# A change to a kernel

A Trainium2 kernel in raw Bass for eight cores. Each change is traced through the code before it is run; then its result is given, and at the end why.

## The inputs

From the reference program:

~~~python
D_MODEL = 1024
BATCH = 1
SEQ = 1024
DEPTH = 1
CHUNK = 64
MEM_LEN = 256
Q_BLOCK = 128
FOX_HEADS = 8
FOX_HEAD_DIM = 64
FOX_WIDTH = FOX_HEADS * FOX_HEAD_DIM
FORGET_BIAS = 2.0
SSM_GROUP = 16
SSM_WIDTH = 512
SSM_GROUPS = SSM_WIDTH // SSM_GROUP
SSM_STATE = 64
DT_MIN = 1e-3
DT_MAX = 1e-1
CA_HEADS = 8
CA_HEAD_DIM = 64
CA_WIDTH = CA_HEADS * CA_HEAD_DIM
CA_LEFT_CHUNKS = 8
CA_BAND = (CA_LEFT_CHUNKS + 1) * CHUNK
REL_MIN = -(CHUNK - 1)
REL_MAX = 4 * CHUNK
N_REL = REL_MAX - REL_MIN + 1
N_BRANCH = 3
XA_HEADS = 4
XA_HEAD_DIM = D_MODEL // XA_HEADS
D_FF = 2816
CONV_WIDTH = 3
DN_ALPHA = (2 * DEPTH) ** 0.25
DN_BETA = (8 * DEPTH) ** -0.25
LN_EPS = 1e-5
NEG_INF = -1e30
_SPLITS = (FOX_WIDTH, FOX_WIDTH, FOX_WIDTH, FOX_HEADS, SSM_WIDTH,
           CA_WIDTH, CA_WIDTH, CA_WIDTH, D_MODEL, D_MODEL, D_MODEL)
N_IN = sum(_SPLITS)
kernel_name = "hybrid_fox_s5_chunkattn_deepnorm"
~~~

The reference program's inputs, by name, type and shape, before any split over the cores:

~~~text
x: float32 [1, 1024, 1024]
mem: float32 [1, 256, 1024]
w_in: float32 [1, 1024, 6664]
b_in: float32 [1, 6664]
ssm_lambda_re: float32 [1, 32, 64]
ssm_lambda_im: float32 [1, 32, 64]
ssm_log_dt: float32 [1, 32]
ssm_b_re: float32 [1, 32, 64, 16]
ssm_b_im: float32 [1, 32, 64, 16]
ssm_c_re: float32 [1, 32, 16, 64]
ssm_c_im: float32 [1, 32, 16, 64]
ssm_d: float32 [1, 512]
ca_rel_bias: float32 [1, 8, 320]
w_fox_o: float32 [1, 512, 1024]
w_ssm_glu: float32 [1, 512, 2048]
w_ca_o: float32 [1, 512, 1024]
w_o: float32 [1, 1024, 1024]
xa_wq: float32 [1, 1024, 1024]
xa_wkv: float32 [1, 1024, 2048]
xa_wo: float32 [1, 1024, 1024]
ffn_w_up: float32 [1, 1024, 5632]
ffn_conv_w: float32 [1, 3, 2816]
ffn_conv_b: float32 [1, 2816]
ffn_w_down: float32 [1, 2816, 1024]
ln_g: float32 [1, 3, 1024]
ln_b: float32 [1, 3, 1024]
~~~

## The kernel

This version passes the check below. Parts that the changes do not touch are left out, as marked.

~~~python
from contextlib import ExitStack
import concourse.bass as bass
from concourse import mybir
F32 = mybir.dt.float32
F32R = mybir.dt.float32r
BF16 = mybir.dt.bfloat16
ALU = mybir.AluOpType
ACT = mybir.ActivationFunctionType
AXX = mybir.AxisListType.X
CORES = 8
P = 128
D = 1024
S = 1024
KD = D // P
HALF = 512
HD = 64
HEADS = 8
PAIRS = HEADS // 2
QN = S // CORES
HALO = 2
OWN = QN + HALO
NX = S + HALO
PRIOR = NX - OWN
NPB = PRIOR // P
K0 = HALO
CA0 = NX - OWN - 8 * 64 - 64 + HALO
CAK = NX - CA0
CAQ = 640
CAH = 576
MEM = 256
XH_HEADS = 4
FF_TILES = 22
ALPHA = 2.0 ** 0.25
LN_EPS = 1e-5
DOUBLED = 2.0
EPS = (DOUBLED * DOUBLED * LN_EPS, LN_EPS)
NEG = -1e30
LOWEST = -3.0e38
TWO_PI = 6.283185307179586
RND = 12582912.0
PI_A = 6.28125
PI_B = 1014.0 / 2 ** 19
PI_C = TWO_PI - PI_A - PI_B
ST = 16
NPRM = 17
VN = 132
PC = 4 * 256
STAGES = (("su", 2), ("fk", 2), ("fv", 2), ("ck", 2), ("cv", 2), ("fq", 2), ("cq", 2), ("gs", 4),
# ... lines 49 to 55 left out
NA = SLOT0["fq"]
RAW_A = 2
RING = 4
PAIR_LIST = []
# ... lines 60 to 70 left out
PAIR_PIECE = {m: pcs for m, (_, _, pcs) in enumerate(PAIR_LIST)}
STAGE_PAIRS = {n: [m for m, (s, _, _) in enumerate(PAIR_LIST) if s == n] for n, _ in STAGES[5:]}
SLOT_END = {q // 2: m for m, pcs in PAIR_PIECE.items() for q in pcs}
LO_POOL = [2, 3]
def ring_place(q):
    return q % RING
def lo_count(q):
    return sum((k in LO_POOL) == (q in LO_POOL) for k in range(q + 1))
EXTRA_HOMES = ((8, PAIR0["km"] - 1), (9, PAIR0["km"] - 1), (10, PAIR0["km"] - 1), (11, PAIR0["km"] - 1),
               (12, PAIR0["vl"]), (13, PAIR0["xo"]))
def homes():
    place, gate = {n: n % RAW_A for n in range(NA)}, {}
    free = [(-1, b) for b in range(8)] + sorted((m, b) for b, m in EXTRA_HOMES)
    for n in range(NA, N_SLOTS):
        gate[n], place[n] = free.pop(0)
        free = sorted(free + [(SLOT_END[n], place[n])])
    return place, gate
HOME, HOME_GATE = homes()
def pair_bank(m):
    name, j, _ = PAIR_LIST[m]
    if name == "vl":
        return 2
    if name in ("up", "down"):
        return 4 + (m - PAIR0["up"]) % 4
    return 4 + m % 2
PAIR_BANK = [pair_bank(m) for m in range(len(PAIR_LIST))]
PAIR_BEFORE = [max((k for k in range(m) if PAIR_BANK[k] == PAIR_BANK[m]), default=None)
               for m in range(len(PAIR_LIST))]
ACT_EMPTIES = ("fq", "cq", "gs", "gate", "km", "vm", "vl", "xq")
def emptied_count(m):
    act = PAIR_LIST[m][0] in ACT_EMPTIES
    return sum((PAIR_LIST[k][0] in ACT_EMPTIES) == act for k in range(m + 1))
T_BANK = (2, 6)
X_BANK, XT_BANK, XV_BANK = (0, 1, 4, 5, 6), (7, 6), (0, 1)
CK_CHUNK = CAK // 2
BLOCKS = []
# ... lines 107 to 113 left out
    BLOCKS += [(SLOT0["ck"] + _s, "ck", 2 * _s + f, c) for f in range(2) for c in range(2)]
for _s in range(2):
    BLOCKS += [(SLOT0["cv"] + _s, "cv", _s, b) for b in range(6)]
FIRST = {}
for _j, (_s, _, _, _) in enumerate(BLOCKS):
    FIRST.setdefault(_s, _j)
N_BLOCKS = len(BLOCKS)
EARLY_BLOCKS = 2
SCAN_LAG = 3
TABLE_GROUPS = ST // 2
TURN_AFTER = {FIRST[SLOT0["fk"] + 1] + _h: range(4 * _h, 4 * _h + 4) for _h in range(2)}
G_AFTER = {}
for _t, _b in enumerate([1, 1, 2, 2, 3, 3] + [4, 4, 5, 6, 7, 8, 9, 10, 10, 11]):
    G_AFTER.setdefault(FIRST[SLOT0["fk"] + 1] + _b, []).append(_t)
assert FIRST[SLOT0["fv"]] == FIRST[SLOT0["fk"] + 1] + 4
SCAN_AFTER = {FIRST[SLOT0["fv"] + 1] + 4 + 5 * k // 4: k for k in range(ST + SCAN_LAG)}
UNITS = [("fox", -1)] + [("fox", h) for h in range(HEADS)] + [("ca", -1)] + [("ca", h) for h in range(HEADS)]
N_UNITS = len(UNITS)
FIRST_FILL = STAGE_PAIRS["gs"][0]
_fill = STAGE_PAIRS["gs"][1:] + STAGE_PAIRS["glu"] + STAGE_PAIRS["gate"] + STAGE_PAIRS["foxo"][:2]
FILL_COUNT = (N_UNITS - 1) * [1] + [4]
assert len(FILL_COUNT) == N_UNITS and sum(FILL_COUNT) == len(_fill)
FILL = [_fill[sum(FILL_COUNT[:u]):sum(FILL_COUNT[:u + 1])] for u in range(N_UNITS)]
B_COL = {"fk": 0, "ck": 4, "fv": 8, "cv": 12, "su": 16, "fq": 20, "cq": 24, "gate": 28}
N_SMALL = 15
EXP_STEP, SIN_STEP = 4, 15
def gate_tile(m):
    stage, j, _ = PAIR_LIST[m]
    return KD + 2 * j if stage == "gs" or j >= 4 else 2 * j
def unit_width(u):
    kind, h = UNITS[u]
    return S if kind == "fox" else CAH if h < 0 else CAQ
def turns(u):
    kind, h = UNITS[u]
    if kind == "fox":
        cols = [(P * b, b) for b in range(8)]
    elif h < 0:
        cols = [(0, 0)] + [(64 + P * b, b + 1) for b in range(4)]
    else:
        cols = [(P * b, b) for b in range(5)]
    return [cols[:4], cols[4:]]
def hybrid_layer(nc, xT, x_own, memT, w_slots, w_ff, b_ff, b_cols, su_bias, valid_u, valid_k, fox_halo_mask,
                 ca_mask, ca_halo_mask, halo_on, g_row, b_row, back_count, lam_re, lam_im, log_dt, b_re, b_im, c_re, c_im,
                 ssm_d, rel, rel_halo, conv, ln_cols, cum_scratch, out):
    with ExitStack() as ctx:
        sem = lambda name: ctx.enter_context(nc.semaphore(name))
        base, KB = 16512, 1024
        def at(name, kb, cols, dt=F32):
            return nc.alloc_sbuf_tensor_at(name, [P, cols], dt, offset=base + int(kb * KB))
        XH, XL = at("XH", 0, KD * NX, F32R), at("XL", 32.25, KD * NX, F32R)
        WH, WL = at("WH", 80.5, RING * PC, F32R), at("WL", 96.5, RING * PC, F32R)
        KTF, VF = at("KTF", 112.5, PAIRS * S), at("VF", 128.5, 8 * HALF)
        KTC, VC = at("KTC", 144.5, PAIRS * CAK), at("VC", 155.5, 6 * HALF)
        VT = at("VT", 167.5, ST * 2 * VN)
        XRAW = at("XRAW", 112.5, KD * NX)
        TT_ = at("TT", 120.5, ST * 2 * P)
        DBL = at("DBL", 128.5, 2 * ST * 64)
        BTMP = at("BTMP", 136.5, 256)
        TJ = at("TJ", 128.5, ST * 2 * P)
        BRAW, CRAW, BBAR = at("BRAW", 167.5, 512), at("CRAW", 169.5, 512), at("BBAR", 171.5, 512)
        FFB, FFE = at("FFB", 173.5, S), at("FFE", 177.5, S)
        UTOK = at("UTOK", 144.5, NPB * HALF)
        WFFH, WFFL = at("WFFH", 159, KD * P, F32R), at("WFFL", 163, KD * P, F32R)
        MG_ = at("MAGS", 159, ST * P)
        R12 = at("R12", 159, 2 * ST * 2 * NPB)
        ZZ = at("ZZ", 161, 2 * ST * NPB)
        SS = at("SS", 162.5, 2 * ST * NPB)
        HT_ = at("HORNER", 164, 2 * ST * NPB)
        IDN, ONES = at("IDN", 184, P), at("ONES", 184.5, P)
        IDB, CMB = at("IDB", 185, P, BF16), at("CMB", 185.25, P, BF16)
        BC, WARM = at("BC", 185.5, 52), at("WARM", 185.71875, 1)
        CONV, LNC = at("CONV", 185.75, FF_TILES * 4), at("LNC", 186.125, 4 * KD)
        DC = at("DC", 186.375, 8)
        MX = at("MX", 186.5, 8)
        UOWN = at("UOWN", 186.5625, PAIRS * OWN)
        PRM = at("PRM", 188.625, ST * NPRM)
        SP = at("SP", 189.75, 24 * ST)
        BT, CT = at("BT", 191.25, 4 * 256), at("CT", 195.25, ST * 64)
        BP = at("BP", 199.25, 2 * 512)
        GT = at("GT", 203.25, 2 * 448)
        VK8 = at("VK8", 203.25, S)
        VROW, SUB = at("VROW", 203.25, PRIOR), at("SUB", 191.25, HALF)
        BACKN = at("BACKN", 167, P)
        WFF = at("WFF", 207.25, 64)
        T4, YG = at("T4", 199.25, 4 * OWN), at("YG", 201.3125, 4 * OWN)
        P4, HH = at("P4", 203.375, 4 * OWN), at("HH", 205.4375, 4 * OWN)
        RAWS = [at(f"RAW{b}", kb, 2048) for b, kb in enumerate(
            (64.5, 72.5, 80.5, 96.5, 88.5, 104.5, 0, 8, 175.75, 189, 133.5, 141.5, 167.5, 16))]
        SB = at("SB", 16, 2 * S)
        MB = at("MB", 24, 2 * S)
        PT = at("PT", 32, 2 * 8 * OWN)
        SBH, MBH = at("SBH", 40.25, S), at("MBH", 44.25, S)
        HT = at("HT", 48.25, 2 * P)
        GATES = at("GATES", 49.5, 24 * OWN)
        TG = at("TG", 62, 2 * 2 * OWN)
        QF, QC = at("QF", 175.75, PAIRS * OWN), at("QC", 177.8125, PAIRS * OWN)
        OF, OC = at("OF", 179.875, PAIRS * OWN), at("OC", 181.9375, PAIRS * OWN)
        XRES = at("XRES", 201.25, KD * OWN)
        QBD = {"fox": at("QBDF", 205.3125, 64), "ca": at("QBDC", 205.5625, 64)}
        CAM, CAMH = at("CAM", 193, CAQ), at("CAMH", 195.5, CAH)
        MGD = at("MGD", 112.5, KD * OWN)
        RT, SQ = at("RT", 125, KD * OWN), at("SQ", 129.25, KD * OWN)
        MRAW = at("MRAW", 167.5, KD * MEM)
        KM, VM = at("KM", 157.5, KD * MEM), at("VM", 16, 2 * D)
        QX, OXP = at("QX", 24.25, KD * OWN), at("OXP", 28.5, KD * OWN)
        SX, PTX = at("SX", 57, XH_HEADS * MEM), at("PTX", 39, 2 * 2 * OWN)
        MXX = at("MXX", 56, 4 * (XH_HEADS + 1))
        SXH, HTX = at("SXH", 41.25, MEM), at("HTX", 42.25, 2 * 8)
        QBX = at("QBX", 42.5, 64)
        XF = at("XF", 44.5, KD * OWN)
        LNT = at("LNT", 49.5, 4 * OWN)
        HP = at("HP", 112.5, FF_TILES * QN)
        CV, GL = at("CV", 62, 2 * QN), at("GL", 63, 2 * QN)
        YT, XFT = at("YT", 149.5, D), at("XFT", 153.5, D)
        GROW, BROW = at("GROW", 157.5, D), at("BROW", 161.5, D)
        STATS = at("STATS", 56.25, 4 * 6 + 8)
        PS = ctx.enter_context(nc.psum_tensor("PS", [P, 8 * HALF], F32))
        bank = lambda b: PS[:, b * HALF:(b + 1) * HALF]
        v3 = lambda t, k, n: t[:, :].rearrange("p (k n) -> p k n", k=k)
        v4 = lambda t, k, c, n: t[:, :].rearrange("p (k c n) -> p k c n", k=k, c=c)
# ... lines 234 to 236 left out
        uown, qf, qc, of, oc = (v3(t, PAIRS, OWN) for t in (UOWN, QF, QC, OF, OC))
        rt, sq, xf, qx, mgd, xres = (v3(t, KD, OWN) for t in (RT, SQ, XF, QX, MGD, XRES))
        ktf, ktc, vf, vc = v3(KTF, PAIRS, S), v3(KTC, PAIRS, CAK), v3(VF, 8, HALF), v3(VC, 6, HALF)
        pt = v4(PT, 2, 8, OWN)
        vt = v4(VT, ST, 2, VN)
        utok = v3(UTOK, NPB, HALF)
        pair_out = lambda m, w=OWN: bank(PAIR_BANK[m])[:, 0:2 * w].rearrange("p (f n) -> p f n", f=2)
        def wh(q):
            return WH[:, ring_place(q) * PC:(ring_place(q) + 1) * PC]
        def wl(q):
            return WL[:, ring_place(q) * PC:(ring_place(q) + 1) * PC]
        def loads_before(n):
            return sum(HOME[k] == HOME[n] for k in range(n + 1))
        def raw_piece(q):
            return RAWS[HOME[q // 2]][:, q % 2 * PC:(q % 2 + 1) * PC]
        params, wff_loaded, sub_loaded = sem("params_loaded"), sem("ff_weights_loaded"), sem("su_bias_loaded")
        xraw = [sem(f"x_loaded{k}") for k in range(KD)]
        x_hi, x_lo, wff_hi, wff_lo = sem("x_hi"), sem("x_lo"), sem("ff_hi"), sem("ff_lo")
        raw = [sem(f"w_loaded{b}") for b in range(len(RAWS))]
        w_hi, w_lo, w_lo_pool = sem("w_hi"), sem("w_lo"), sem("w_lo_pool")
        pair_done, pr_act, pr_dve = sem("pair_done"), sem("pair_emptied_by_act"), sem("pair_emptied_by_dve")
        pool_set, wff_clear, consts = sem("pool_set"), sem("ff_weights_cleared"), sem("consts_built")
        su, sa = sem("setup_dve"), sem("setup_act")
        ff_done, cum_out = sem("forget_logits_done"), sem("cum_stored")
        blk_done, blk_free = sem("block_done"), sem("block_copied")
        bt_turned, bt_copied = sem("bt_turned"), sem("bt_copied")
# ... lines 263 to 265 left out
        bu, turned, yadd, scanned, back, h_ready, ch, y_done = (
            sem("scan_" + n) for n in ("bu", "turned", "yadd", "scanned", "back", "state", "ch", "y_done"))
        xres_loaded = sem("own_x_loaded")
        qbd_ready = sem("q_halo_ready")
        glu_sig = sem("glu_sigmoid")
# ... lines 271 to 293 left out
        def last_block(n):
            return FIRST.get(n + 1, N_BLOCKS) - 1
        def split_hi(act, q):
            n, h = divmod(q, 2)
            if h == 0:
                act.wait_ge(raw[HOME[n]], 16 * loads_before(n))
                if q >= RING:
                    act.wait_ge(blk_done, last_block(n - RING // 2) + 1)
            act.activation(wh(q), raw_piece(q), ACT.Copy).then_inc(w_hi, 1)
        def split_lo(eng, q):
            eng.wait_ge(w_hi, q + 1)
            eng.tensor_tensor(wl(q), raw_piece(q), wh(q).bitcast(F32),
                              ALU.subtract).then_inc(w_lo_pool if q in LO_POOL else w_lo, 1)
        def wait_lo(eng, q):
            eng.wait_ge(w_lo_pool if q in LO_POOL else w_lo, lo_count(q))
        def emptied(m):
            return (pr_act if PAIR_LIST[m][0] in ACT_EMPTIES else pr_dve), emptied_count(m)
        def wait_banks(eng, m):
            if PAIR_BEFORE[m] is not None:
                eng.wait_ge(*emptied(PAIR_BEFORE[m]))
        def wait_loaded(pe, m):
            for n in sorted({q // 2 for q in PAIR_PIECE[m]}):
                pe.wait_ge(raw[HOME[n]], 16 * loads_before(n))
        def wait_pair(eng, m):
            eng.wait_ge(pair_done, m + 1)
# ... lines 319 to 331 left out
        def pe_block(pe, j):
# ... lines 333 to 336 left out
            if j >= 4:
                pe.wait_ge(blk_free, j - 3)
            dst = bank(j % 4)
            for k in range(KD):
                q, kk = 2 * s + k // 4, k % 4
                if kind in ("u", "fv", "cv"):
                    p0 = {"u": P * b, "fv": K0 + P * b, "cv": CA0 + (64 + P * (b - 1) if b else 0)}[kind]
                    w = slice(kk * 256, kk * 256 + 256)
                    for x_, w_ in ((xh, wh), (xh, wl), (xl, wh)):
                        mm = pe.matmul(dst[:, 0:256], x_[:, k, p0:p0 + P], w_(q)[:, w],
                                       start=(k == 0 and x_ is xh and w_ is wh),
                                       stop=(k == KD - 1 and x_ is xl and kind != "u"))
                else:
                    p0, n = {"o": (PRIOR, OWN), "fk": (K0 + HALF * b, HALF),
                             "ck": (CA0 + CK_CHUNK * b, CK_CHUNK)}[kind]
                    w = slice(kk * 256 + a % 2 * P, kk * 256 + a % 2 * P + P)
                    for i, (w_, x_) in enumerate(((wh, xh), (wh, xl), (wl, xh))):
                        mm = pe.matmul(dst[:, 0:n], w_(q)[:, w], x_[:, k, p0:p0 + n],
                                       start=(k == 0 and i == 0), stop=(k == KD - 1 and i == 2))
            if kind == "u":
                pe.wait_ge(sub_loaded, 32)
                mm = pe.matmul(dst[:, 0:256], VROW[32:33, P * b:P * b + P], SUB[32:33, 256 * a:256 * a + 256],
                               start=False, stop=True)
            mm.then_inc(blk_done, 1)
        def act_block(act, j):
            s, kind, a, b = BLOCKS[j]
            src = bank(j % 4)
            act.wait_ge(blk_done, j + 1)
            if kind in ("u", "fv", "cv"):
                dst = {"u": utok, "fv": vf, "cv": vc}[kind][:, b, 256 * a:256 * a + 256]
                act.activation(dst, src[:, 0:256], ACT.Copy).then_inc(blk_free, 1)
            else:
                dst, n, scale, col = {"o": (uown[:, a, :], OWN, 1.0, "su"),
                                      "fk": (ktf[:, a, HALF * b:HALF * b + HALF], HALF, 0.125, "fk"),
                                      "ck": (ktc[:, a, CK_CHUNK * b:CK_CHUNK * (b + 1)], CK_CHUNK, 0.125,
                                             "ck")}[kind]
                c = B_COL[col] + a
                act.activation(dst, src[:, 0:n], ACT.Identity, bias=BC[:, c:c + 1],
                               scale=scale).then_inc(blk_free, 1)
        def pe_prior(pe, t):
            pe.wait_ge(tj_copied, TABLE_GROUPS)
            if t >= 2:
                pe.wait_ge(g_used, t - 1)
            pe.wait_ge(blk_free, 2 * (NPB + 2))
            for c in range(2):
                mm = pe.matmul(bank(4 + t % 2)[:, c * 32 * NPB:(c + 1) * 32 * NPB],
                               TJ[:, (2 * t + c) * P:(2 * t + c + 1) * P], utok[:, :, 32 * t:32 * t + 32],
                               start=True, stop=True)
            mm.then_inc(g_done, 1)
        def dve_prior(dve, t):
# ... lines 387 to 400 left out
        def pe_scan_in(pe, k):
            i, tau = divmod(k, 4)
            r = slice(32 * tau, 32 * tau + 32)
            pe.wait_ge(bt_copied, 2)
            pe.wait_ge(h0, 1)
            if k:
                pe.wait_ge(turned, k)
            for m in range(2):
                mm = pe.matmul(bank(6)[:, m * OWN:(m + 1) * OWN], BT[r, i * 256 + m * P:i * 256 + (m + 1) * P],
                               uown[r, i, :], start=True, stop=True)
            mm.then_inc(bu, 1)
        def pe_scan_out(pe, k):
            i, tau = divmod(k, 4)
            pe.wait_ge(h_ready, k + 1)
            if i and tau == 0:
                pe.wait_ge(y_done, i)
            for m in range(2):
                h_at = (k % 2) * 2 * OWN + m * OWN
                mm = pe.matmul(bank(7)[32 * tau:32 * tau + 32, 0:OWN],
                               CT[:, k * 64 + m * 32:k * 64 + m * 32 + 32], HH[:, h_at:h_at + OWN],
                               start=(m == 0), stop=(m == 1))
            mm.then_inc(ch, 1)
# ... lines 423 to 460 left out
        def pool_scan(pool, k):
            if k < ST:
                g = k % 2 * 2 * OWN
                t4 = lambda m: T4[:, m * OWN:(m + 1) * OWN]
                pool.wait_ge(turned, k + 1)
                if k >= 2:
                    pool.wait_ge(back, k - 1)
                pool.tensor_tensor(YG[:, g:g + OWN], t4(0), t4(1), ALU.add).then_inc(yadd, 1)
                pool.tensor_tensor(YG[:, g + OWN:g + 2 * OWN], t4(3), t4(2), ALU.subtract).then_inc(yadd, 1)
            if k:
                j = k - 1
                h = j % 2 * 2 * OWN
                p4 = lambda m: P4[:, m * OWN:(m + 1) * OWN]
                pool.wait_ge(back, j + 1)
                if j >= 2:
                    pool.wait_ge(ch, j - 1)
                pool.tensor_tensor(HH[:, h:h + OWN], p4(0), p4(1), ALU.subtract)
                pool.tensor_tensor(HH[:, h + OWN:h + 2 * OWN], p4(2), p4(3), ALU.add).then_inc(h_ready, 1)
        head_index = lambda u: u - 1 if UNITS[u][0] == "fox" else u - 2
        unit_of_head = lambda v: v + 1 if v < HEADS else v + 2
        def score_rows(u):
            return slice(0, 16) if UNITS[u][1] < 0 else slice(0, P)
        def prob_tile(u):
            return SBH[:, :] if UNITS[u][1] < 0 else SB[:, head_index(u) % 2 * S:(head_index(u) % 2 + 1) * S]
# ... lines 485 to 508 left out
        def pe_turn(pe, u, g):
            if g == 0:
                pe.wait_ge(p_ready, u + 1)
            if u:
                pe.wait_ge(t_copied, 2 * u - 1 + g)
            src = prob_tile(u)
            for i, (col, _) in enumerate(turns(u)[g]):
                mm = pe.transpose(bank(T_BANK[g])[:, i * P:(i + 1) * P], src[:, col:col + P], IDN[:, :])
            mm.then_inc(t_ready, 1)
        def act_turn(act, u, g):
# ... lines 519 to 523 left out
            if h < 0:
                c0 = (0 if kind == "fox" else P) + 16 * b0
                act.activation(HT[:, c0:c0 + 16 * n].rearrange("p (b q) -> p b q", q=16), src[:, :, 0:16],
                               ACT.Copy).then_inc(t_copied, 1)
            else:
                v = head_index(u)
                if g == 0 and v >= 2:
                    act.wait_ge(pv, v - 1)
                act.activation(pt[:, v % 2, b0:b0 + n, HALO:OWN], src, ACT.Copy).then_inc(t_copied, 1)
        def pool_halo_cols(pool, v):
            kind, h = UNITS[unit_of_head(v)]
            pool.wait_ge(t_copied, 2 if kind == "fox" else 2 * (HEADS + 2))
            if v >= 2:
                pool.wait_ge(pv, v - 1)
            c0, n, b0 = (0, 8, 0) if kind == "fox" else (P, 4, 1)
            src = HT[:, c0 + 16 * b0:c0 + 16 * (b0 + n)].rearrange("p (b q h) -> p b q h", q=HALO, h=HEADS)
            pool.tensor_copy(pt[:, v % 2, 0:n, 0:HALO], src[:, :, :, h]).then_inc(ht_copied, 1)
# ... lines 541 to 566 left out
        def act_values(act, u):
            kind, h = UNITS[u]
            if h < 0 or h % 2 == 0:
                return
            v = head_index(u)
            i, p = v // 2, h // 2
            act.wait_ge(pv, v + 1)
            dst, c = (of, B_COL["fv"] + p) if kind == "fox" else (oc, B_COL["cv"] + p)
            act.activation(dst[:, p, :], bank(3)[:, 0:OWN], ACT.Identity,
                           bias=BC[:, c:c + 1]).then_inc(o_copied, 1)
# ... lines 577 to 596 left out
        def act_exp(act, u):
            n, b, r = unit_width(u), u % 2, score_rows(u)
            x = prob_tile(u)[r, 0:n]
            act.wait_ge(nmax, u + 1)
            act.activation(x, x, ACT.Exp, bias=MX[r, 2 + b:3 + b],
                           accum_out=MX[r, 4 + b:5 + b]).then_inc(exp_done, 1)
        def dve_normalise(dve, u):
            n, b, r = unit_width(u), u % 2, score_rows(u)
            x = prob_tile(u)[r, 0:n]
            dve.wait_ge(exp_done, u + 1)
            dve.reciprocal(MX[r, 6 + b:7 + b], MX[r, 4 + b:5 + b]).then_inc(rsum, 1)
            dve.wait_ge(rsum, u + 1)
            dve.tensor_scalar(x, x, MX[r, 6 + b:7 + b], None, ALU.mult).then_inc(p_ready, 1)
        def pe_sums(pe, dst, src, w, ready, done):
            pe.wait_ge(*ready)
            for k in range(KD):
                mm = pe.matmul(dst[:, 0:w], ONES[:, :], src[:, k, :], start=(k == 0), stop=(k == KD - 1))
            mm.then_inc(done, 1)
        halves_of = lambda h: slice(4 * h, 4 * h + 4)
        def pe_variance(pe, which, x2, w):
            ln = lns[which]
            for k in range(KD):
                if k % 4 == 0:
                    pe.wait_ge(ln["squared"], k // 4 + 1)
                mm = pe.matmul(bank(1)[:, 0:w], ONES[:, :], x2[:, k, :], start=(k == 0), stop=(k == KD - 1))
            mm.then_inc(ln["var"], 1)
        def pe_ln(pe, which, x, x2, w, ready):
            pe_sums(pe, bank(0), x, w, ready, lns[which]["mean"])
            pe_variance(pe, which, x2, w)
        def dve_ln_begin(dve, which, x, w):
            ln = lns[which]
            dve.wait_ge(ln["mean"], 1)
            for h in range(2):
                dve.tensor_tensor(x[:, halves_of(h), :], x[:, halves_of(h), :],
                                  bank(0)[:, 0:w].unsqueeze(1).to_broadcast([P, 4, w]),
                                  ALU.subtract).then_inc(ln["centred"], 1)
        def dve_ln_end(dve, which, x, y, w, chain):
            ln = lns[which]
# ... lines 635 to 650 left out
        def ln_col(which, c, k):
            return LNC[:, (2 * which + c) * KD + k:(2 * which + c) * KD + k + 1]
        def ln_normalise(eng, which, x, w, h):
            return eng.tensor_tensor(x[:, halves_of(h), :], x[:, halves_of(h), :],
                                     LNT[:, 2 * OWN:2 * OWN + w].unsqueeze(1).to_broadcast([P, 4, w]), ALU.mult)
        def pool_ln_end(pool, which, x, w):
            pool.wait_ge(lns[which]["rstd"], 1)
            ln_normalise(pool, which, x, w, 1).then_inc(lns[which]["normed"], 1)
        def act_ln_begin(act, which, x, x2, w):
            ln = lns[which]
            act.activation(WARM[:, :], DC[:, 5:6], ACT.Sqrt)
            for h in range(2):
                act.wait_ge(ln["centred"], h + 1)
                act.activation(x2[:, halves_of(h), :], x[:, halves_of(h), :], ACT.Square).then_inc(
                    ln["squared"], 1)
        def act_ln_sqrt(act, which, w):
            ln = lns[which]
            act.wait_ge(ln["veps"], 1)
            act.activation(LNT[:, OWN:OWN + w], LNT[:, 0:w], ACT.Sqrt).then_inc(ln["sqrt"], 1)
        def act_ln_scale(act, which, x, y, w):
            ln = lns[which]
            act.wait_ge(ln["normed"], 1)
            for k in range(4, KD):
                act.activation(y[:, k, :], x[:, k, :], ACT.Identity, bias=ln_col(which, 1, k),
                               scale=ln_col(which, 0, k)).then_inc(ln["scaled"], 1)
        def dve_ln_mask(dve):
            ln = lns[1]
            for h in range(2):
                ks = halves_of(h)
                dve.wait_ge(*((ln["scaled"], 4) if h else (ln["scaled0"], 1)))
                dve.tensor_scalar(xf[:, ks, 0:HALO], xf[:, ks, 0:HALO], DC[:, 6:7], None,
                                  ALU.mult).then_inc(ln["masked"], 1)
# ... lines 683 to 687 left out
        def pe_x_scores(pe, u):
            if u == 0:
                pe.wait_ge(xa["q_halo"], 1)
            chunks = range(KD) if u == 0 else range(2 * u - 2, 2 * u)
            for c in chunks:
                q = QBX[:, 8 * c:8 * c + 8] if u == 0 else qx[:, c, HALO:OWN]
                mm = pe.matmul(bank(X_BANK[u])[x_rows(u), 0:MEM], q, km[:, c, :], start=(c == chunks[0]),
                               stop=(c == chunks[-1]))
            mm.then_inc(xa["s"], 1)
        def dve_x_max(dve, u):
            r = x_rows(u)
            dve.wait_ge(xa["s"], u + 1)
            dve.reduce_max(x_col(r, 0, u), bank(X_BANK[u])[r, 0:MEM], AXX).then_inc(xa["max"], 1)
            dve.wait_ge(xa["max"], u + 1)
            dve.tensor_scalar(x_col(r, 1, u), x_col(r, 0, u), -1.0, None, ALU.mult).then_inc(xa["nmax"], 1)
        def act_x_exp(act, u):
            r = x_rows(u)
            act.wait_ge(xa["nmax"], u + 1)
            act.activation(x_prob(u)[r, :], bank(X_BANK[u])[r, 0:MEM], ACT.Exp, bias=x_col(r, 1, u),
                           accum_out=x_col(r, 2, u)).then_inc(xa["exp"], 1)
        def dve_x_normalise(dve, u):
            r = x_rows(u)
            dve.wait_ge(xa["exp"], u + 1)
            dve.reciprocal(x_col(r, 3, u), x_col(r, 2, u)).then_inc(xa["rsum"], 1)
            dve.wait_ge(xa["rsum"], u + 1)
            x = x_prob(u)[r, :]
            dve.tensor_scalar(x, x, x_col(r, 3, u), None, ALU.mult).then_inc(xa["p"], 1)
        def pe_x_turn(pe, u):
            pe.wait_ge(xa["p"], u + 1)
            if u == 1:
                pe.wait_ge(xa["exp"], XH_HEADS + 1)
            if u >= 2:
                pe.wait_ge(xa["copied"], u - 1)
            for c in range(2):
                mm = pe.transpose(bank(XT_BANK[u % 2])[:, c * P:(c + 1) * P], x_prob(u)[:, c * P:(c + 1) * P], IDN[:, :])
            mm.then_inc(xa["t"], 1)
        def act_x_turn(act, u):
            src = bank(XT_BANK[u % 2])[:, 0:2 * P].rearrange("p (b q) -> p b q", q=P)
            act.wait_ge(xa["t"], u + 1)
            if u == 0:
                act.activation(HTX[:, :].rearrange("p (b q) -> p b q", b=2), src[:, :, 0:2 * XH_HEADS],
                               ACT.Copy).then_inc(xa["copied"], 1)
            else:
                if u >= 3:
                    act.wait_ge(xa["pv"], u - 2)
                act.activation(ptx[:, (u - 1) % 2, :, HALO:OWN], src, ACT.Copy).then_inc(xa["copied"], 1)
        x_out = lambda h: bank(XV_BANK[h % 2]).rearrange("p (c n) -> p c n", c=2)[:, :, 0:OWN]
        def pe_x_values(pe, h):
# ... lines 736 to 747 left out
        def act_x_values(act, h):
            act.wait_ge(xa["pv"], h + 1)
            act.activation(oxp[:, 2 * h:2 * h + 2, :], x_out(h), ACT.Copy).then_inc(xa["out"], 1)
        quarter = lambda t, j: t[:, j * 256:(j + 1) * 256]
        stat = lambda j: STATS[:, 24 + j:25 + j]
        def pe_turn_residual(pe):
            pe.wait_ge(lns[1]["masked"], 2)
            for k in range(KD):
                mm = pe.transpose(bank(2 + k // 4)[:, k % 4 * P:(k % 4 + 1) * P], xf[:, k, HALO:OWN], IDN[:, :])
                if k % 4 == 3:
                    mm.then_inc(ln3["turned"], 1)
        def act_residual(act):
            for h in range(2):
                act.wait_ge(ln3["turned"], h + 1)
                act.activation(XFT[:, h * HALF:(h + 1) * HALF], bank(2 + h), ACT.Copy).then_inc(ln3["copied"], 1)
        def pe_down(pe, m):
            wait_banks(pe, m)
            wait_loaded(pe, m)
            dst = bank(PAIR_BANK[m])[:, 0:256]
            for k in range(FF_TILES):
                pe.wait_ge(*emptied(STAGE_PAIRS["up"][k]))
                w = raw_piece(PAIR_PIECE[m][k // 4])
                mm = pe.matmul(dst, hp[:, k, :], w[:, k % 4 * 256:(k % 4 + 1) * 256], start=(k == 0),
                               stop=(k == FF_TILES - 1))
            mm.then_inc(pair_done, 1)
        def dve_down(dve, m):
            j = m - PAIR0["down"]
            if j == 0:
                dve.wait_ge(ln3["copied"], 2)
            wait_pair(dve, m)
            dve.scalar_tensor_tensor(quarter(YT, j), quarter(XFT, j), ALPHA, bank(PAIR_BANK[m])[:, 0:256],
                                     ALU.mult, ALU.add).then_inc(pr_dve, 1)
            dve.wait_ge(*emptied(m))
            dve.bn_stats(STATS[:, 6 * j:6 * j + 6], quarter(YT, j)).then_inc(ln3["stats"], 1)
# ... lines 782 to 797 left out
        def act_rows(act):
            act.wait_ge(ln3["step"], 1)
            act.activation(stat(3), stat(2), ACT.Sqrt).then_inc(ln3["sqrt"], 1)
            act.wait_ge(ln3["ready"], 1)
            for j in range(4):
                act.activation(quarter(YT, j), quarter(YT, j), ACT.Identity, bias=stat(6),
                               scale=stat(4)).then_inc(ln3["normed"], 1)
        def pool_rows(pool):
            pool.wait_ge(ln3["params"], 32)
            for j in range(4):
                pool.wait_ge(ln3["scaled"], j + 1)
                pool.tensor_tensor(quarter(YT, j), quarter(YT, j), quarter(BROW, j), ALU.add).then_inc(
                    ln3["shifted"], 1)
        block = ctx.enter_context(nc.Block())
        @block.sync
        def _(sp_):
            def load(n):
                if n < NA:
                    if n >= RAW_A:
                        for h in range(2):
                            wait_lo(sp_, 2 * (n - RAW_A) + h)
                elif HOME_GATE[n] >= 0:
                    sp_.wait_ge(pair_done, HOME_GATE[n] + 1)
                elif HOME[n] < RAW_A:
                    for h in range(2):
                        wait_lo(sp_, 2 * (NA - RAW_A + HOME[n]) + h)
                elif HOME[n] < 4:
                    sp_.wait_ge(blk_done, last_block(NA - 2) + 1)
                else:
                    sp_.wait_ge(blk_done, N_BLOCKS)
                sp_.dma_start(RAWS[HOME[n]][:, :], w_slots[n]).then_inc(raw[HOME[n]], 16)
            for k in range(KD):
                sp_.dma_start(XRAW[:, k * NX:(k + 1) * NX], xT[k]).then_inc(xraw[k], 16)
            for n in range(2):
                load(n)
            sp_.dma_start(VROW[32:33, :], valid_u).then_inc(sub_loaded, 16)
            sp_.dma_start(SUB[32:33, :], su_bias).then_inc(sub_loaded, 16)
            small = ((SP[:, 0:16], lam_re), (SP[:, 16:32], lam_im), (SP[:, 32:48], log_dt),
                     (BRAW[:, 0:256], b_re), (BRAW[:, 256:512], b_im),
                     (CRAW[:, 0:256], c_re), (CRAW[:, 256:512], c_im),
                     (DC[:, 0:4], ssm_d), (DC[0:8, 4:5], b_ff), (DC[:, 6:7], halo_on), (BC[:, :], b_cols),
                     (CONV[:, :], conv), (LNC[:, :], ln_cols), (BACKN[:, :], back_count), (VK8[0:8, :], valid_k))
            assert len(small) == N_SMALL
            for dst, src in small:
                sp_.dma_start(dst, src).then_inc(params, 16)
            for n in range(2, N_SLOTS):
                load(n)
            for j in range(4):
                sp_.wait_ge(ln3["shifted"], j + 1)
                sp_.dma_start(out[:, j * 256:(j + 1) * 256], quarter(YT, j)).then_inc(out_stored, 16)
            sp_.wait_ge(out_stored, 64)
        @block.gpsimd
        def _(pool):
# ... lines 851 to 862 left out
                               base=0, pattern=[[-1, P]], channel_multiplier=1)
            pool.affine_select(out=CMB[:, :], in_=CMB[:, :], compare_op=ALU.is_ge, fill=NEG,
                               base=0, pattern=[[-1, P]], channel_multiplier=1).then_inc(consts, 1)
            for q in LO_POOL:
                split_lo(pool, q)
            pool.wait_ge(cum_ready, 1)
            pool.dma_start(cum_scratch, FFE[0:8, :]).then_inc(cum_out, 16)
            for k in range(ST + 1):
                pool_scan(pool, k)
            pool.wait_ge(y_done, PAIRS)
            pool.dma_start(CAM[:, :], ca_mask).then_inc(masks_in, 16)
            pool.dma_start(CAMH[0:16, :], ca_halo_mask).then_inc(masks_in, 16)
            pool.dma_start(XRES[:, :].rearrange("p (k t) -> p k t", k=KD),
                           x_own.rearrange("k p t -> p k t")).then_inc(xres_loaded, 16)
            pool.memset(QBD["fox"][:, :], 0.0)
            pool.memset(QBD["ca"][:, :], 0.0).then_inc(pool_set, 1)
            pool.dma_start(MRAW[:, :].rearrange("p (k t) -> p k t", k=KD),
                           memT.rearrange("k p t -> p k t")).then_inc(mem_loaded, 16)
            pool.wait_ge(blk_done, N_BLOCKS)
            pool.memset(SBH[:, :], 0.0).then_inc(pool_set, 1)
            pool.wait_ge(cum_out, 16)
            for q in range(HALO):
                pool.dma_start(MBH[8 * q:8 * q + 8, :], cum_scratch).then_inc(halo_in, 16)
            pool.dma_start(MB[0:16, S:2 * S], fox_halo_mask).then_inc(halo_in, 16)
            def rows(v):
# ... lines 888 to 893 left out
                else:
                    pool.dma_start(MB[:, b * S:b * S + CAQ], rel[v - HEADS]).then_inc(mb_ca[b], 16)
                    pool.wait_ge(masks_in, 32)
                    pool.wait_ge(mb_ca[b], 16 * ((v - HEADS) // 2 + 1))
                    pool.tensor_tensor(MB[:, b * S:b * S + CAQ], MB[:, b * S:b * S + CAQ], CAM[:, :],
                                       ALU.add).then_inc(ca_ready, 1)
            rows(0)
# ... lines 901 to 904 left out
            pool.wait_ge(s_sum, 1)
            pool.dma_start(MBH[0:16, 0:CAH], rel_halo).then_inc(halo_in, 16)
            pool.wait_ge(halo_in, 64)
            pool.wait_ge(masks_in, 32)
# ... lines 909 to 928 left out
                pool.tensor_copy(ptx[:, h % 2, :, 0:HALO], src[:, :, :, h]).then_inc(xa["halo_cols"], 1)
            pool.wait_ge(xa["s"], XH_HEADS + 1)
            for dst, src in ((GROW, g_row), (BROW, b_row)):
                pool.dma_start(dst[:, :], src.partition_broadcast(P)).then_inc(ln3["params"], 16)
            pool_ln_end(pool, 1, rt, OWN)
            pool_rows(pool)
        @block.scalar
        def _(act):
            act.dma_start(WFF[:, :], w_ff).then_inc(wff_loaded, 16)
            act.wait_ge(wff_loaded, 16)
            act.wait_ge(wff_clear, 1)
            act.activation(v3(WFFH, KD, P)[:, :, 0:8], v3(WFF, KD, 8), ACT.Copy).then_inc(wff_hi, 1)
            for k in range(KD):
                act.wait_ge(xraw[k], 16)
                act.activation(xh[:, k, :], XRAW[:, k * NX:(k + 1) * NX], ACT.Copy).then_inc(x_hi, 1)
            for q in range(RING):
                split_hi(act, q)
            act.wait_ge(params, 16 * N_SMALL)
            act.activation(spv(4), spv(2), ACT.Exp).then_inc(sa, 1)
            act.wait_ge(su, EXP_STEP)
            act.activation(spv(6), spv(5), ACT.Exp).then_inc(sa, 1)
            act.activation(spv(23), spv(5), ACT.Exp, scale=float(P)).then_inc(sa, 1)
            act.wait_ge(ff_done, 1)
            for t in range(ST):
                ex = act.activation(MG_[:, t * P:(t + 1) * P], BACKN[:, :], ACT.Exp,
                                    scale=spv(5)[:, t:t + 1])
            ex.then_inc(mags, 1)
# ... lines 956 to 964 left out
            def copy_bt():
                for c in range(2):
                    act.wait_ge(bt_turned, c + 1)
                    act.activation(BT[:, c * HALF:(c + 1) * HALF], bank(6 + c), ACT.Copy).then_inc(bt_copied, 1)
            def copy_table(n):
                g = TABLE_GROUPS - 1 - n
                act.wait_ge(tt_turned, n + 1)
                act.activation(TJ[:, g * HALF:(g + 1) * HALF], bank(4 + n % 4), ACT.Copy).then_inc(tj_copied, 1)
            for j in range(EARLY_BLOCKS, N_BLOCKS):
                s = BLOCKS[j][0]
# ... lines 975 to 985 left out
            def after_pair(m):
# ... lines 987 to 1006 left out
                elif stage == "km":
                    act.activation(km[:, two, :], ps, ACT.Copy, scale=0.0625).then_inc(pr_act, 1)
                elif stage == "xq":
                    act.activation(qx[:, two, :], ps, ACT.Copy).then_inc(pr_act, 1)
                else:
                    c = j + (len(STAGE_PAIRS["vm"]) if stage == "vl" else 0)
                    act.activation(vm[:, :, c * 256:(c + 1) * 256], ps, ACT.Copy).then_inc(pr_act, 1)
            for m in STAGE_PAIRS["fq"] + STAGE_PAIRS["cq"]:
                after_pair(m)
# ... lines 1016 to 1057 left out
        def _(pe):
            pe.wait_ge(wff_lo, 1)
            for k in range(KD):
                pe.wait_ge(x_lo, k + 1)
                for i, (w_, x_) in enumerate(((WFFH, xh), (WFFH, xl), (WFFL, xh))):
                    for t in range(2):
# ... lines 1064 to 1067 left out
            for j in range(N_BLOCKS):
# ... lines 1069 to 1093 left out
                if k is not None:
                    if k >= SCAN_LAG:
                        pe_scan_out(pe, k - SCAN_LAG)
                    if k < ST:
                        pe_scan_in(pe, k)
            pe.wait_ge(xres_loaded, 16)
            for m in STAGE_PAIRS["fq"] + STAGE_PAIRS["cq"]:
                pe_pair(pe, m, xres)
# ... lines 1102 to 1129 left out
            def memory_pair(m):
                dst = pair_out(m, 256)
                wait_banks(pe, m)
                wait_loaded(pe, m)
                for f in range(2):
                    for k in range(KD):
                        w = raw_piece(PAIR_PIECE[m][k // 4])[:, k % 4 * 256:(k % 4 + 1) * 256]
                        fs = slice(f * P, (f + 1) * P)
                        a, b = (w[:, fs], mraw[:, k, :]) if PAIR_LIST[m][0] == "km" else (mraw[:, k, fs], w)
                        mm = pe.matmul(dst[:, f, :], a, b, start=(k == 0), stop=(k == KD - 1))
                mm.then_inc(pair_done, 1)
# ... lines 1141 to 1173 left out
        def _(dve):
            count = {"su": 0, "dv": 0}
            def link(ins):
                count["su"] += 1
                ins.then_inc(su, 1)
                dve.wait_ge(su, count["su"])
            def chain(ins):
                count["dv"] += 1
                ins.then_inc(dv, 1)
                dve.wait_ge(dv, count["dv"])
            v = spv
            E = lambda c, m: PRM[:, :].rearrange("p (t n) -> p t n", n=NPRM)[:, :, 8 * c + m]
            Eb = lambda c, m, n: PRM[:, :].rearrange("p (t n) -> p t n", n=NPRM)[
                :, :, 8 * c + m:8 * c + m + 1].to_broadcast([P, ST, n])
            TT, TS, STT = dve.tensor_tensor, dve.tensor_scalar, dve.scalar_tensor_tensor
            dve.wait_ge(wff_hi, 1)
            TT(v3(WFFL, KD, P)[:, :, 0:8], v3(WFF, KD, 8), v3(WFFH, KD, P)[:, :, 0:8].bitcast(F32),
               ALU.subtract).then_inc(wff_lo, 1)
            for k in range(KD):
                dve.wait_ge(x_hi, k + 1)
                TT(xl[:, k, :], XRAW[:, k * NX:(k + 1) * NX], xh[:, k, :].bitcast(F32),
                   ALU.subtract).then_inc(x_lo, 1)
            for q in range(RING):
                if q not in LO_POOL:
                    split_lo(dve, q)
            link(dve.memset(DC[:, 5:6], 1.0))
            dve.wait_ge(params, 16 * N_SMALL)
            link(TS(BC[:, 0:8], BC[:, 0:8], 0.125, None, ALU.mult))
            TS(BC[:, 28:52], BC[:, 28:52], 0.5, None, ALU.mult)
            link(TS(v(3), v(0), -1e-4, None, ALU.min))
            dve.wait_ge(sa, 1)
            link(TT(v(5), v(3), v(4), ALU.mult))
            assert count["su"] == EXP_STEP, count
            link(TT(v(7), v(1), v(4), ALU.mult))
            link(TS(v(8), v(7), 1.0 / TWO_PI, RND, ALU.mult, ALU.add))
# ... lines 1209 to 1216 left out
            link(TS(v(10), v(10), 0.0, None, ALU.max))
            assert count["su"] == SIN_STEP, count
            dve.wait_ge(ff_done, 1)
            for t in range(2):
                TS(FFB[0:8, t * HALF:(t + 1) * HALF], bank(4 + t)[0:8, :], DC[0:8, 4:5], None,
                   ALU.add).then_inc(ffs, 1)
            dve.wait_ge(ffs, 2)
# ... lines 1224 to 1228 left out
            def unit(c, s):
                TT(v(16), c, c, ALU.mult)
                link(TT(v(17), s, s, ALU.mult))
                link(TT(v(16), v(16), v(17), ALU.add))
                link(TS(v(16), v(16), -0.5, 1.5, ALU.mult, ALU.add))
                TT(c, c, v(16), ALU.mult)
                link(TT(s, s, v(16), ALU.mult))
# ... lines 1236 to 1292 left out
            def forget_sums():
                link(TS(FFB[0:8, :], FFB[0:8, :], 0.0, None, ALU.min))
                dve.wait_ge(ffa, 2)
                link(TT(FFB[0:8, :], FFB[0:8, :], FFE[0:8, :], ALU.subtract))
                link(dve.tensor_tensor_scan(FFE[0:8, :], DC[0:8, 5:6].to_broadcast([8, S]),
                                            FFB[0:8, :], 0.0, ALU.mult, ALU.subtract))
                TT(FFE[0:8, :], FFE[0:8, :], VK8[0:8, :], ALU.add).then_inc(cum_ready, 1)
# ... lines 1300 to 1379 left out
            def halo_queries(kind, q):
                dve.wait_ge(*emptied(PAIR0["fq" if kind == "fox" else "cq"] + 1))
                for h in range(HEADS):
                    p, hh = divmod(h, 2)
                    r = slice(HD * hh, HD * hh + HD)
                    cp = dve.tensor_copy(QBD[kind][r, 16 * p + h:16 * p + h + 9:8], q[r, p, 0:HALO])
                cp.then_inc(qbd_ready, 1)
# ... lines 1387 to 1439 left out
def kernel(**inputs):
# ... lines 1441 to 1447 left out
    part = {n: (w_in[:, a:b], b_in[a:b]) for n, a, b in
            zip(("fq", "fk", "fv", "ff", "su", "cq", "ck", "cv", "gate"), cuts, cuts[1:])}
    def piece(w, k, c):
        rows = w[k * P:(k + 4) * P, c]
        full = np.zeros((4 * P, 256), f32)
        full[:len(rows)] = rows
        return full.reshape(4, P, 256).transpose(1, 0, 2).reshape(P, PC)
# ... lines 1455 to 1482 left out
    shared = {
# ... lines 1484 to 1488 left out
        "back_count": np.tile(np.arange(P - 1, -1, -1, dtype=f32), (P, 1)),
# ... lines 1490 to 1503 left out
    for c in range(CORES):
# ... lines 1505 to 1511 left out
        arrays = {
            **shared, "xT": window.reshape(KD, P, NX), "x_own": window[:, PRIOR:].reshape(KD, P, OWN),
            "valid_u": (token[:PRIOR] >= 0).astype(f32).reshape(1, -1),
            "valid_k": np.tile(hide(token[K0:] >= 0), (HEADS, 1)),
# ... lines 1516 to 1521 left out
    args = {k[3:]: nc.dram_tensor(k, a.shape, mybir.dt.from_np(a.dtype), kind="ExternalInput").ap()
            for k, a in maps[0].items()}
    args["cum_scratch"] = nc.dram_tensor("cum_scratch", (8, S), F32, kind="Internal").ap()
    args["out"] = nc.dram_tensor("out_dram", (QN, D), F32, kind="ExternalOutput").ap()
# ... lines 1526 to 1529 left out
~~~

## The check

Each version is built for the chip and then run in the instruction-level simulator with its race detector on. The run must end, and the outputs must be finite and agree with the reference within bounds. A version can fail by a data race, a semaphore race, a deadlock, NaN or inf, wrong values, a read of memory that it has not written, or a refusal by the build. The simulator fills memory that was never written with NaN and refuses most reads of bytes that still belong to an earlier tile.

## Change 1, to the kernel above

~~~diff
--- before.py
+++ after.py
@@ -120,6 +120,8 @@
 N_BLOCKS = len(BLOCKS)
 EARLY_BLOCKS = 2
 SCAN_LAG = 3
+XRES_TILES = 4
+assert KD * OWN <= XRES_TILES * 2 * VN
 TABLE_GROUPS = ST // 2
 TURN_AFTER = {FIRST[SLOT0["fk"] + 1] + _h: range(4 * _h, 4 * _h + 4) for _h in range(2)}
 G_AFTER = {}
@@ -193,12 +195,13 @@
         GT = at("GT", 203.25, 2 * 448)
         VK8 = at("VK8", 203.25, S)
         VROW, SUB = at("VROW", 203.25, PRIOR), at("SUB", 191.25, HALF)
+        VROWR, SUBH, SUBL = at("VROWR", 138, PRIOR, F32R), at("SUBH", 193.25, HALF, F32R), at("SUBL", 141.5, HALF, F32R)
         BACKN = at("BACKN", 167, P)
         WFF = at("WFF", 207.25, 64)
         T4, YG = at("T4", 199.25, 4 * OWN), at("YG", 201.3125, 4 * OWN)
         P4, HH = at("P4", 203.375, 4 * OWN), at("HH", 205.4375, 4 * OWN)
         RAWS = [at(f"RAW{b}", kb, 2048) for b, kb in enumerate(
-            (64.5, 72.5, 80.5, 96.5, 88.5, 104.5, 0, 8, 175.75, 189, 133.5, 141.5, 167.5, 16))]
+            (64.5, 72.5, 80.5, 96.5, 88.5, 104.5, 0, 8, 175.75, 189, 133.5, 141.5, 197, 16))]
         SB = at("SB", 16, 2 * S)
         MB = at("MB", 24, 2 * S)
         PT = at("PT", 32, 2 * 8 * OWN)
@@ -208,12 +211,12 @@
         TG = at("TG", 62, 2 * 2 * OWN)
         QF, QC = at("QF", 175.75, PAIRS * OWN), at("QC", 177.8125, PAIRS * OWN)
         OF, OC = at("OF", 179.875, PAIRS * OWN), at("OC", 181.9375, PAIRS * OWN)
-        XRES = at("XRES", 201.25, KD * OWN)
+        XRES = at("XRES", 167.5, KD * OWN)
         QBD = {"fox": at("QBDF", 205.3125, 64), "ca": at("QBDC", 205.5625, 64)}
-        CAM, CAMH = at("CAM", 193, CAQ), at("CAMH", 195.5, CAH)
+        CAM, CAMH = at("CAM", 188.75, CAQ), at("CAMH", 191.25, CAH)
         MGD = at("MGD", 112.5, KD * OWN)
         RT, SQ = at("RT", 125, KD * OWN), at("SQ", 129.25, KD * OWN)
-        MRAW = at("MRAW", 167.5, KD * MEM)
+        MRAW = at("MRAW", 197, KD * MEM)
         KM, VM = at("KM", 157.5, KD * MEM), at("VM", 16, 2 * D)
         QX, OXP = at("QX", 24.25, KD * OWN), at("OXP", 28.5, KD * OWN)
         SX, PTX = at("SX", 57, XH_HEADS * MEM), at("PTX", 39, 2 * 2 * OWN)
@@ -250,6 +253,7 @@
         def raw_piece(q):
             return RAWS[HOME[q // 2]][:, q % 2 * PC:(q % 2 + 1) * PC]
         params, wff_loaded, sub_loaded = sem("params_loaded"), sem("ff_weights_loaded"), sem("su_bias_loaded")
+        sub_hi, sub_lo = sem("su_bias_hi"), sem("su_bias_lo")
         xraw = [sem(f"x_loaded{k}") for k in range(KD)]
         x_hi, x_lo, wff_hi, wff_lo = sem("x_hi"), sem("x_lo"), sem("ff_hi"), sem("ff_lo")
         raw = [sem(f"w_loaded{b}") for b in range(len(RAWS))]
@@ -354,9 +358,11 @@
                         mm = pe.matmul(dst[:, 0:n], w_(q)[:, w], x_[:, k, p0:p0 + n],
                                        start=(k == 0 and i == 0), stop=(k == KD - 1 and i == 2))
             if kind == "u":
-                pe.wait_ge(sub_loaded, 32)
-                mm = pe.matmul(dst[:, 0:256], VROW[32:33, P * b:P * b + P], SUB[32:33, 256 * a:256 * a + 256],
-                               start=False, stop=True)
+                pe.wait_ge(sub_hi, 2)
+                pe.wait_ge(sub_lo, 1)
+                for part in (SUBH, SUBL):
+                    mm = pe.matmul(dst[:, 0:256], VROWR[32:33, P * b:P * b + P], part[32:33, 256 * a:256 * a + 256],
+                                   start=False, stop=(part is SUBL))
             mm.then_inc(blk_done, 1)
         def act_block(act, j):
             s, kind, a, b = BLOCKS[j]
@@ -830,8 +836,6 @@
                 sp_.dma_start(XRAW[:, k * NX:(k + 1) * NX], xT[k]).then_inc(xraw[k], 16)
             for n in range(2):
                 load(n)
-            sp_.dma_start(VROW[32:33, :], valid_u).then_inc(sub_loaded, 16)
-            sp_.dma_start(SUB[32:33, :], su_bias).then_inc(sub_loaded, 16)
             small = ((SP[:, 0:16], lam_re), (SP[:, 16:32], lam_im), (SP[:, 32:48], log_dt),
                      (BRAW[:, 0:256], b_re), (BRAW[:, 256:512], b_im),
                      (CRAW[:, 0:256], c_re), (CRAW[:, 256:512], c_im),
@@ -869,11 +873,12 @@
             pool.dma_start(cum_scratch, FFE[0:8, :]).then_inc(cum_out, 16)
             for k in range(ST + 1):
                 pool_scan(pool, k)
+                if k == XRES_TILES:
+                    pool.dma_start(XRES[:, :].rearrange("p (k t) -> p k t", k=KD),
+                                   x_own.rearrange("k p t -> p k t")).then_inc(xres_loaded, 16)
             pool.wait_ge(y_done, PAIRS)
             pool.dma_start(CAM[:, :], ca_mask).then_inc(masks_in, 16)
             pool.dma_start(CAMH[0:16, :], ca_halo_mask).then_inc(masks_in, 16)
-            pool.dma_start(XRES[:, :].rearrange("p (k t) -> p k t", k=KD),
-                           x_own.rearrange("k p t -> p k t")).then_inc(xres_loaded, 16)
             pool.memset(QBD["fox"][:, :], 0.0)
             pool.memset(QBD["ca"][:, :], 0.0).then_inc(pool_set, 1)
             pool.dma_start(MRAW[:, :].rearrange("p (k t) -> p k t", k=KD),
@@ -935,6 +940,8 @@
         @block.scalar
         def _(act):
             act.dma_start(WFF[:, :], w_ff).then_inc(wff_loaded, 16)
+            act.dma_start(VROW[32:33, :], valid_u).then_inc(sub_loaded, 16)
+            act.dma_start(SUB[32:33, :], su_bias).then_inc(sub_loaded, 16)
             act.wait_ge(wff_loaded, 16)
             act.wait_ge(wff_clear, 1)
             act.activation(v3(WFFH, KD, P)[:, :, 0:8], v3(WFF, KD, 8), ACT.Copy).then_inc(wff_hi, 1)
@@ -943,6 +950,10 @@
                 act.activation(xh[:, k, :], XRAW[:, k * NX:(k + 1) * NX], ACT.Copy).then_inc(x_hi, 1)
             for q in range(RING):
                 split_hi(act, q)
+            act.wait_ge(sub_loaded, 32)
+            act.activation(SUBH[32:33, :], SUB[32:33, :], ACT.Copy).then_inc(sub_hi, 1)
+            act.wait_ge(x_lo, KD)
+            act.activation(VROWR[32:33, :], VROW[32:33, :], ACT.Copy).then_inc(sub_hi, 1)
             act.wait_ge(params, 16 * N_SMALL)
             act.activation(spv(4), spv(2), ACT.Exp).then_inc(sa, 1)
             act.wait_ge(su, EXP_STEP)
@@ -1196,6 +1207,8 @@
             for q in range(RING):
                 if q not in LO_POOL:
                     split_lo(dve, q)
+            dve.wait_ge(sub_hi, 1)
+            TT(SUBL[32:33, :], SUB[32:33, :], SUBH[32:33, :].bitcast(F32), ALU.subtract).then_inc(sub_lo, 1)
             link(dve.memset(DC[:, 5:6], 1.0))
             dve.wait_ge(params, 16 * N_SMALL)
             link(TS(BC[:, 0:8], BC[:, 0:8], 0.125, None, ALU.mult))
~~~

### Trace

1. The diff, hunk by hunk.
 - `XRES_TILES = 4`, with an assert on XRES's size against VT tiles.
 - New `VROWR` (138 KB, 896 cols, F32R), `SUBH` (193.25) and `SUBL` (141.5), 512 cols each. RAWS[12] moves 167.5 to 197.
 - XRES moves 201.25 to 167.5, CAM 193 to 188.75, CAMH 195.5 to 191.25, MRAW 167.5 to 197.
 - New semaphores `sub_hi`, `sub_lo`.
 - The bias matmul of "u" blocks becomes two F32R matmuls behind `sub_hi` 2 and `sub_lo` 1.
 - The VROW and SUB DMAs leave sync for scalar.
 - The XRES DMA moves into the pool scan loop at k == 4.
 - Scalar makes SUBH and VROWR; vector makes SUBL.

2. Constants. NX = 1026, OWN = 130, PRIOR = 896. XRES is 8·130·4 = 4160 bytes, 167.5 to 171.5625. One VT tile is 2·132·4 = 1056 bytes and four are 4224, so the assert holds (1040 <= 1056 columns) and tile 4 begins at 171.625. No total grows: WFF still ends highest, at 207.5 KB.

3. Do VROWR (138 to 141.5) and SUBL (141.5 to 143.5) destroy raw x? XRAW spans 112.5 to 144.5625, 4104 bytes per k. VROWR lies over k = 6 and 7, SUBL over k = 7. Scalar writes VROWR after `act.wait_ge(x_lo, KD)`, so all eight vector subtractions of XRAW have completed, and each of those waited `x_hi`, which covers scalar's own reads. SUBL is written by vector after its own x_lo loop and two `split_lo`, on a strict FIFO queue; scalar's last XRAW read is behind `dve.wait_ge(x_hi, 8)`. The loads of XRAW were waited through `xraw[k]`. The order closes.

4. Who overwrites VROWR and SUBL before the matmuls read them? DBL ends at 136.5, BTMP at 137.5, TT_ at 136.5: none reaches 138. TJ (128.5 to 144.5) and VF (same range) do. The first `copy_table` writes group 7, 142.5 to 144.5, over part of SUBL, after `act.wait_ge(tt_turned, 1)`. The turning is keyed by `TURN_AFTER` from `FIRST[SLOT0["fk"] + 1]`, past the su slots whose u blocks read these rows. The Trainium skill (TensorE page) says matmuls start and complete in program order, so that increment covers the u reads. VF's writer waits `blk_done` of an fv block, later still.

5. SUBH (193.25 to 195.25) lies on BT's second half, SUB on its first. `copy_bt` writes them at c = 0 and 1 behind `bt_turned` 1 and 2. The exact PE place of the BT turn is in left-out lines. In the passing code the c = 0 write had to follow every PE read of SUB; c = 1 waits for a higher count from the same in-order engine, so it follows every read of SUBH too. The new readers of SUB are scalar, whose read precedes `sub_hi` 2, and vector, whose read precedes `sub_lo`, both of which PE waits before the u matmul. RAWS[9] comes far later.

6. VROW (203.25 to 206.75, row 32) against GT: its only reader is now scalar, before `sub_hi` 2; PE waits that before u blocks, `pe_prior` waits their copies, and vector's GT work follows `g_done`. VK8 uses rows 0 to 7 only, disjoint from row 32.

7. Can the new waits form a cycle? Scalar: two DMA issues, WFF, eight x_hi, four split_hi, `sub_loaded` 32, SUBH (sub_hi = 1), `x_lo` 8, VROWR (sub_hi = 2). Vector: x_lo needs only x_hi; `split_lo` for q = 0, 1 needs w_hi 1, 2; then `sub_hi` 1. Pool splits q = 2, 3 on its own. Scalar depends on vector only for x_lo, which comes before vector's new wait. PE needs both at block 0, and neither producer waits on PE before it: `split_hi` has q < RING = 4, so no blk_done wait. No cycle.

8. Semaphore counts: sub_loaded gets 16 + 16 and is waited at 32, all of both DMAs. sub_hi is raised only by scalar, in order, so vector's wait for 1 means SUBH. sub_lo has one increment.

9. Are the operands legal and the values right? VROWR and SUBH are F32R outputs of scalar copies, SUBL an F32R output of vector, the same forms as wh and wl. The three SBUF operands of the subtraction all start at partition 32, so no two-quadrant case arises. The matmuls have K = 1 at partition 32, M = 128, N = 256, inside one bank. The Trainium skill states no bar on float32r at that row position; it only says float32r forces the column group, and M is full here. The valid flags are 0 or 1, exact in F32R, and hi + lo restores the bias. `start=False` adds onto the block; `stop` falls on SUBL only.

10. Is XRES written while VT tiles 0 to 3 are in use? `pool_scan(pool, 4)` waits `turned` 5 and `back` 3, then with j = 3 `pool.wait_ge(back, 4)`, before reading all four P4 products of tile 3. The DMA is issued after that. Trips: k = 0 waits turned 1; k = 1 waits turned 2 and back 1; k = 4 as above; k = 16 waits back 16. dve_scan's body is left out, but back = 4 must follow tile 3's last product for Pool's P4 read to be correct, and those products are the last use of a turning table. The starting state (h0) precedes `pe_scan_in(0)`. The DMA ends 64 bytes before tile 4, still live. The setup contents BRAW, CRAW and BBAR there had already given way to VT.

11. Does anything later land on XRES? RAWS[12] and MRAW have left 167.5. VC ends at 167.5, BACKN at 167.5, RAWS[8] begins at 175.75, QF at 175.75, BROW ends at 165.5. Nothing intersects 167.5 to 171.5625. PE still waits `xres_loaded` 16 before fq.

12. CAM (188.75 to 191.25) now covers PRM and SP, CAMH (191.25 to 193.5) BT. Both DMAs follow `pool.wait_ge(y_done, PAIRS)`. That needs ch 16, hence h_ready 16, back 16 and every scan, so the per-tile decay columns in SP have been read. PRM serves the table building ahead of it. UOWN ends at 188.59375, clear of 188.75. RAWS[9] (189 to 197) overlaps them, gated by pair_done of PAIR0["km"]; the CA heads and their masks precede that pair. The old places lay under RAWS[9] too, and the new extents meet the same gate.

13. MRAW (197 to 205) covers CT's tail, T4, YG and part of P4. Its DMA also follows `y_done`: CT's PE reads end before ch 16, T4 and P4 reads by Pool end before h_ready 16, YG's before back 16. QBD starts at 205.3125 and is untouched. Does RAWS[12], at the same address, arrive too early? Its gate is completion of pair PAIR0["vl"], the relation both had at 167.5; had XRES stayed at 201.25 this would collide, but it has moved. RAWS[9] ends exactly at 197. WFF at 207.25 is beyond.

14. Weighing. No fault found. The riskiest new access is the XRES DMA over VT tiles 0 to 3, closed by `pool.wait_ge(back, j + 1)` at j = 3. Next is VROWR inside XRAW, closed by `act.wait_ge(x_lo, KD)`. What remains is an unseen late reader of SP, PRM or VT in the left-out lines. The forecast is a pass.

Verdict before the run: it passes the check (chance of passing: 85 in 100).

### Result

The version failed with a data race.

~~~text
RaceCondition: Single-core race (core 0)
WRITE(SUBL_98) without proper synchronization with prior op READ(XRAW_58) which is DVE instruction #9, but this WRITE is only synchronized with DVE instructions through #0.
Prior Instruction I-5201 : DVE TensorTensor wait:S[x_hi]>=8 out=[dt.float32r@XL_50_set+7182:[[8208, 128], [1, 1026]]] in=[dt.float32@XRAW_58_set+7182:[[8208, 128], [1, 1026]], dt.float32@XH_49_set+7182:[[8208, 128], [1, 1026]]] op=AluOpType.subtract  update:S[x_lo]++1
Current Instruction I-5207 : DVE TensorTensor wait:S[su_bias_hi]>=1 out=[dt.float32r@SUBL_98_set+16384:[[512, 1], [1, 512]]] in=[dt.float32@SUB_95_set+16384:[[512, 1], [1, 512]], dt.float32@SUBH_97_set+16384:[[512, 1], [1, 512]]] op=AluOpType.subtract  update:S[su_bias_lo]++1
~~~

## Why change 1 failed

Another version passed the same check. Against the failing version:

~~~diff
--- before.py
+++ after.py
@@ -1208,6 +1208,7 @@
                 if q not in LO_POOL:
                     split_lo(dve, q)
             dve.wait_ge(sub_hi, 1)
+            dve.wait_ge(x_lo, KD)
             TT(SUBL[32:33, :], SUB[32:33, :], SUBH[32:33, :].bitcast(F32), ALU.subtract).then_inc(sub_lo, 1)
             link(dve.memset(DC[:, 5:6], 1.0))
             dve.wait_ge(params, 16 * N_SMALL)
~~~

The vector loop ends with I-5201, which reads `XRAW[:, k * NX:(k + 1) * NX]` for k = 7. That slice spans about 140.55 to 144.56 KB. `SUBL` is placed at 141.5 to 143.5 KB, so the added `TT(SUBL[32:33, :], ...)`, I-5207, overwrites bytes that I-5201 reads, on the same engine.

I-5207 waits only for `sub_hi` 1. Scalar gives that count with the SUBH copy, before its own `act.wait_ge(x_lo, KD)`, so it carries no news of I-5201's completion. The message says so: vector is synchronized with its own instructions only "through #0".

The deciding rule is the message's: program order on vector does not count as completion for a write after a read. The code shows the overlap and the missing wait.

The repair's `dve.wait_ge(x_lo, KD)` waits for eight increments, the last being I-5201's own. It supplies a real completion order; it does not hide anything.

On a chip harm is unlikely (not run). The vector page says that the next op normally starts after the pipe empties, and two `split_lo` subtractions of 1024 columns stand between the pair. Its measured same-engine failures are reads after writes, removed by one intervening op. This is an inference.

The kernel before the change had no SUBL and wrote nothing there at this point.

The trace in hindsight. Step 3 found the right overlap and then closed it wrongly: "SUBL is written by vector after its own x_lo loop and two `split_lo`, on a strict FIFO queue". It took issue order as completion order and checked scalar's last XRAW read, but no count covering vector's own. The printed code showed the gap: VROWR stands behind `act.wait_ge(x_lo, KD)`, while SUBL has only `dve.wait_ge(sub_hi, 1)`, raised before that wait. The `link` helper, which waits for its own `su` count after each instruction, also showed that vector order is made by semaphores here.

Step 8 read `sub_hi` 1 correctly as "SUBH" but did not ask what else that count left unordered. Step 12 is slightly off: old CAMH ran from 195.5 to 197.75 KB, beyond RAWS[9]'s end at 197. Step 13 omitted that MRAW at 197 to 205 also covers BP and parts of GT and VK8. Neither slip bears on this result. Step 14 repeated step 3's gap by naming only VROWR.

To carry over. When a new buffer is laid over one that the same vector queue read earlier, look for an explicit drain or a wait on a count that the last such read or a later vector compute instruction raises; a count from another engine helps only if it carries news of the read's completion.
